# HGRN phase: separate hand-offs for the decay-scaled keys and the decay-scaled queries between the scalar, vector and tensor engines

A Trainium2 kernel in raw Bass, reviewed for correctness before it was run.

## The reference

~~~python
import math, functools
import jax, jax.numpy as jnp
from jax import lax
import numpy as np
D_MODEL = 1024
BATCH = 1
SEQ = 1024
DEPTH = 1
DEC_BATCH = 8
DEC_SEQ = 4
PAST_LEN = 4096
PAGE_SIZE = 128
HEAD_DIM = 64
ATT_WIDTH = D_MODEL // 2
ATT_HEADS = ATT_WIDTH // HEAD_DIM
ATT_BRANCHES = ((128, 1), (512, 4), (2048, 16))
ATT_WINDOW = max(w for w, _ in ATT_BRANCHES)
ATT_SCALE = HEAD_DIM ** -0.5
HGRN_WIDTH = D_MODEL // 2
HGRN_DK = 128
HGRN_DV = 128
HGRN_HEADS = HGRN_WIDTH // HGRN_DK
HGRN_CHUNK = 64
MIX_WIDTH = ATT_WIDTH + HGRN_WIDTH
IN_SPLITS = (ATT_WIDTH, ATT_WIDTH, ATT_WIDTH, HGRN_WIDTH, HGRN_WIDTH, HGRN_WIDTH, HGRN_WIDTH)
IN_COLS = sum(IN_SPLITS)
N_KEYS = 128
N_EXPERTS = N_KEYS * N_KEYS
PEER_HEADS = 8
PEER_DKEY = 256
PEER_TOPK = 16
PEER_BLOCK = 128
EPS = 1e-6
kernel_name = "hybrid_dilated_attn_hgrn2_peer_step"
def rmsnorm(x, w):
    xf = x.astype(jnp.float32)
    y = xf * lax.rsqrt(jnp.mean(xf * xf, axis=-1, keepdims=True) + EPS)
    return (y * w.astype(jnp.float32)).astype(x.dtype)
def dilated_branch_prompt(q, k, v, dil, steps):
    B, S, H, Dh = q.shape
    L = S // dil
    nb = -(-L // steps)
    Lp = nb * steps
    def to_blocks(t):
        t = t.reshape(B, L, dil, H, Dh).transpose(0, 2, 1, 3, 4)
        t = jnp.pad(t, ((0, 0), (0, 0), (0, Lp - L), (0, 0), (0, 0)))
        return t.reshape(B, dil, nb, steps, H, Dh)
    def with_prev(t):
        prev = jnp.pad(t[:, :, :-1], ((0, 0), (0, 0), (1, 0), (0, 0), (0, 0), (0, 0)))
        return jnp.concatenate([prev, t], axis=3)
    qb, kb, vb = to_blocks(q), to_blocks(k), to_blocks(v)
    kw, vw = with_prev(kb), with_prev(vb)
    s = jnp.einsum('brnqhd,brnkhd->brnhqk', qb, kw, preferred_element_type=jnp.float32)
    a = jnp.arange(steps)[:, None]
    c = jnp.arange(2 * steps)[None, :]
    dist = steps + a - c
    blk = jnp.arange(nb)[:, None, None]
    valid = (dist >= 0) & (dist <= steps) & ((blk > 0) | (c >= steps))
    s = jnp.where(valid[:, None], s, -jnp.inf)
    m = jnp.max(s, axis=-1)
    p = jnp.exp(s - m[..., None])
    l = jnp.sum(p, axis=-1)
    acc = jnp.einsum('brnhqk,brnkhd->brnqhd', p, vw.astype(jnp.float32))
    def back(t):
        rest = t.shape[5:]
        t = t.reshape((B, dil, Lp, H) + rest)[:, :, :L]
        t = jnp.swapaxes(t, 1, 2)
        return t.reshape((B, S, H) + rest)
    return (back(jnp.swapaxes(m, 3, 4)), back(jnp.swapaxes(l, 3, 4)), back(acc))
def dilated_branch_sample(q, kk, vv, dil, steps, n_buf):
    T = q.shape[1]
    idx = n_buf + jnp.arange(T)[:, None] - jnp.arange(steps + 1)[None, :] * dil
    valid = idx >= 0
    idxc = jnp.maximum(idx, 0)
    kg = kk[:, idxc]
    vg = vv[:, idxc]
    s = jnp.einsum('bthd,btjhd->bthj', q, kg, preferred_element_type=jnp.float32)
    s = jnp.where(valid[None, :, None, :], s, -jnp.inf)
    m = jnp.max(s, axis=-1)
    p = jnp.exp(s - m[..., None])
    l = jnp.sum(p, axis=-1)
    acc = jnp.einsum('bthj,btjhd->bthd', p, vg.astype(jnp.float32))
    return m, l, acc
def combine_branches(parts):
    m = jnp.stack([p_[0] for p_ in parts])
    l = jnp.stack([p_[1] for p_ in parts])
    acc = jnp.stack([p_[2] for p_ in parts])
    w = jnp.exp(m - jnp.max(m, axis=0, keepdims=True))
    den = jnp.sum(w * l, axis=0)
    num = jnp.sum(w[..., None] * acc, axis=0)
    return num / den[..., None]
def attention_prompt(q, k, v):
    parts = [dilated_branch_prompt(q, k, v, d, w // d) for (w, d) in ATT_BRANCHES]
    out = combine_branches(parts).astype(q.dtype)
    keep = min(ATT_WINDOW, q.shape[1])
    return out, k[:, -keep:], v[:, -keep:]
def attention_sample(q, k, v, cache_k, cache_v):
    n_buf = cache_k.shape[1]
    kk = jnp.concatenate([cache_k.astype(k.dtype), k], axis=1)
    vv = jnp.concatenate([cache_v.astype(v.dtype), v], axis=1)
    parts = [dilated_branch_sample(q, kk, vv, d, w // d, n_buf) for (w, d) in ATT_BRANCHES]
    out = combine_branches(parts).astype(q.dtype)
    return out, kk[:, -n_buf:], vv[:, -n_buf:]
def hgrn2_scan(q, k, i, logf, S0):
    B, L, H, Dk = q.shape
    Dv = i.shape[-1]
    C = HGRN_CHUNK if L % HGRN_CHUNK == 0 else L
    n = L // C
    def chunks(t):
        return jnp.swapaxes(t.reshape(B, n, C, H, t.shape[-1]), 0, 1)
    causal = jnp.arange(C)[:, None] >= jnp.arange(C)[None, :]
    def step(S, inp):
        qc, kc, ic, gc = inp
        b = jnp.cumsum(gc, axis=1)
        inter = jnp.einsum('bchk,bhkv->bchv', qc * jnp.exp(b), S)
        diff = b[:, :, None] - b[:, None, :]
        decay = jnp.exp(jnp.where(causal[None, :, :, None, None], diff, -jnp.inf))
        A = jnp.einsum('bthk,btshk,bshk->bhts', qc, decay, kc)
        intra = jnp.einsum('bhts,bshv->bthv', A, ic)
        b_last = b[:, -1]
        S_new = jnp.exp(b_last)[..., None] * S + jnp.einsum(
            'bshk,bshv->bhkv', kc * jnp.exp(b_last[:, None] - b), ic)
        return S_new, inter + intra
    S_fin, o = lax.scan(step, S0, (chunks(q), chunks(k), chunks(i), chunks(logf)))
    o = jnp.swapaxes(o, 0, 1).reshape(B, L, H, Dv)
    return o, S_fin
def peer(xn, wq, sub_keys, u, v):
    B, T, D = xn.shape
    n = B * T
    xt = xn.reshape(n, D)
    half = PEER_DKEY // 2
    q = (xt @ wq).reshape(n, PEER_HEADS, PEER_DKEY).astype(jnp.float32)
    sk = sub_keys.astype(jnp.float32)
    s1 = jnp.einsum('nhd,hkd->nhk', q[..., :half], sk[:, 0])
    s2 = jnp.einsum('nhd,hkd->nhk', q[..., half:], sk[:, 1])
    v1, i1 = lax.top_k(s1, PEER_TOPK)
    v2, i2 = lax.top_k(s2, PEER_TOPK)
    cand = (v1[..., :, None] + v2[..., None, :]).reshape(n, PEER_HEADS, PEER_TOPK * PEER_TOPK)
    cidx = (i1[..., :, None] * N_KEYS + i2[..., None, :]).reshape(n, PEER_HEADS, PEER_TOPK * PEER_TOPK)
    sv, si = lax.top_k(cand, PEER_TOPK)
    e = jnp.take_along_axis(cidx, si, axis=-1)
    g = jax.nn.softmax(sv, axis=-1)
    pad = (-n) % PEER_BLOCK
    nb = (n + pad) // PEER_BLOCK
    xp = jnp.pad(xt, ((0, pad), (0, 0))).reshape(nb, PEER_BLOCK, D)
    ep = jnp.pad(e, ((0, pad), (0, 0), (0, 0))).reshape(nb, PEER_BLOCK, PEER_HEADS, PEER_TOPK)
    gp = jnp.pad(g, ((0, pad), (0, 0), (0, 0))).reshape(nb, PEER_BLOCK, PEER_HEADS, PEER_TOPK)
    def block(args):
        xb, eb, gb = args
        ue = u[eb]
        act = jax.nn.gelu(jnp.einsum('nd,nhkd->nhk', xb, ue, preferred_element_type=jnp.float32),
                          approximate=False)
        return jnp.einsum('nhk,nhkd->nd', (gb * act).astype(v.dtype), v[eb],
                          preferred_element_type=jnp.float32)
    y = lax.map(block, (xp, ep, gp)).reshape(nb * PEER_BLOCK, D)[:n]
    return y.reshape(B, T, D).astype(xn.dtype)
def layer(x, attn_fn, S0, lb, norm1_w, w_in, hgrn_norm_w, w_out, norm2_w,
          peer_wq, peer_sub_keys, peer_u, peer_v):
    B, T, _ = x.shape
    xn = rmsnorm(x, norm1_w)
    proj = xn @ w_in
    aq, ak, av, hq, hf, hi, hg = jnp.split(proj, list(np.cumsum(IN_SPLITS)[:-1]), axis=-1)
    att, k_state, v_state = attn_fn(
        aq.reshape(B, T, ATT_HEADS, HEAD_DIM) * ATT_SCALE,
        ak.reshape(B, T, ATT_HEADS, HEAD_DIM),
        av.reshape(B, T, ATT_HEADS, HEAD_DIM))
    f = lb + (1.0 - lb) * jax.nn.sigmoid(hf.astype(jnp.float32))
    hh = lambda t, d: t.reshape(B, T, HGRN_HEADS, d)
    o, S = hgrn2_scan(hh(jax.nn.silu(hq.astype(jnp.float32)), HGRN_DK),
                      hh(1.0 - f, HGRN_DK),
                      hh(hi.astype(jnp.float32), HGRN_DV),
                      hh(jnp.log(f), HGRN_DK),
                      S0)
    o = o * lax.rsqrt(jnp.mean(o * o, axis=-1, keepdims=True) + EPS) * hgrn_norm_w.astype(jnp.float32)
    o = o * jax.nn.silu(hh(hg.astype(jnp.float32), HGRN_DV))
    mix = jnp.concatenate([att.reshape(B, T, ATT_WIDTH),
                           o.reshape(B, T, HGRN_WIDTH).astype(x.dtype)], axis=-1)
    h = x + mix @ w_out
    h = h + peer(rmsnorm(h, norm2_w), peer_wq, peer_sub_keys, peer_u, peer_v)
    return h, k_state, v_state, S
def setup_inputs(seed: int = 0) -> dict:
    key = jax.random.key(seed)
    ks = jax.random.split(key, 20)
    f32 = jnp.float32
    win_buf = min(ATT_WINDOW, PAST_LEN)
    nrm = lambda k, shape, s: jax.random.normal(k, shape, f32) * s
    return {
        "x_prompt": nrm(ks[0], (BATCH, SEQ, D_MODEL), 1.0),
        "x_sample": nrm(ks[1], (DEC_BATCH, DEC_SEQ, D_MODEL), 1.0),
        "cache_k_win": nrm(ks[2], (DEPTH, DEC_BATCH, win_buf, ATT_HEADS, HEAD_DIM), 1.0),
        "cache_v_win": nrm(ks[3], (DEPTH, DEC_BATCH, win_buf, ATT_HEADS, HEAD_DIM), 1.0),
        "state_hgrn": nrm(ks[4], (DEPTH, DEC_BATCH, HGRN_HEADS, HGRN_DK, HGRN_DV), 0.5),
        "norm1_w": 1.0 + nrm(ks[5], (DEPTH, D_MODEL), 0.02),
        "w_in": nrm(ks[6], (DEPTH, D_MODEL, IN_COLS), D_MODEL ** -0.5),
        "hgrn_norm_w": 1.0 + nrm(ks[7], (DEPTH, HGRN_DV), 0.02),
        "hgrn_lb_logits": nrm(ks[8], (DEPTH + 1, HGRN_WIDTH), 0.1),
        "w_out": nrm(ks[9], (DEPTH, MIX_WIDTH, D_MODEL), MIX_WIDTH ** -0.5),
        "norm2_w": 1.0 + nrm(ks[10], (DEPTH, D_MODEL), 0.02),
        "peer_wq": nrm(ks[11], (DEPTH, D_MODEL, PEER_HEADS * PEER_DKEY), D_MODEL ** -0.5),
        "peer_sub_keys": nrm(ks[12], (DEPTH, PEER_HEADS, 2, N_KEYS, PEER_DKEY // 2), (PEER_DKEY // 2) ** -0.5),
        "peer_u": nrm(ks[13], (DEPTH, N_EXPERTS, D_MODEL), D_MODEL ** -0.5),
        "peer_v": nrm(ks[14], (DEPTH, N_EXPERTS, D_MODEL), 0.5),
        "norm_f_w": 1.0 + nrm(ks[15], (D_MODEL,), 0.02),
    }
def reference(x_prompt, x_sample, cache_k_win, cache_v_win, state_hgrn, norm1_w, w_in,
              hgrn_norm_w, hgrn_lb_logits, w_out, norm2_w, peer_wq, peer_sub_keys,
              peer_u, peer_v, norm_f_w):
    lb_all = jnp.cumsum(jax.nn.softmax(hgrn_lb_logits.astype(jnp.float32), axis=0), axis=0)
    hp, hs = x_prompt, x_sample
    kp, vp, sp, ksm, vsm, ssm = [], [], [], [], [], []
    for l in range(DEPTH):
        w = (norm1_w[l], w_in[l], hgrn_norm_w[l], w_out[l], norm2_w[l],
             peer_wq[l], peer_sub_keys[l], peer_u[l], peer_v[l])
        S0p = jnp.zeros((hp.shape[0], HGRN_HEADS, HGRN_DK, HGRN_DV), jnp.float32)
        hp, k_, v_, s_ = layer(hp, attention_prompt, S0p, lb_all[l], *w)
        kp.append(k_); vp.append(v_); sp.append(s_.astype(x_prompt.dtype))
        attn_s = functools.partial(attention_sample, cache_k=cache_k_win[l], cache_v=cache_v_win[l])
        hs, k_, v_, s_ = layer(hs, attn_s, state_hgrn[l].astype(jnp.float32), lb_all[l], *w)
        ksm.append(k_); vsm.append(v_); ssm.append(s_.astype(state_hgrn.dtype))
    y_prompt = rmsnorm(hp, norm_f_w)
    y_sample = rmsnorm(hs, norm_f_w)
    return (y_prompt, y_sample, jnp.stack(kp), jnp.stack(vp), jnp.stack(sp),
            jnp.stack(ksm), jnp.stack(vsm), jnp.stack(ssm))
_drawn_inputs = setup_inputs
def setup_inputs(seed=0):
    import zlib
    import numpy as np
    out = dict(_drawn_inputs(seed))
    spreads = {}
    factors = {}
    for name, (base, spread) in spreads.items():
        noise = np.random.default_rng([zlib.crc32(name.encode()), seed]).standard_normal(out[name].shape)
        drawn = base * np.exp(spread * noise) if base else spread * noise
        out[name] = __import__('jax').numpy.asarray(drawn.astype(out[name].dtype))
    for name, factor in factors.items():
        out[name] = (out[name] * factor).astype(out[name].dtype)
    return out
~~~

## The kernel before

This version passed the check below.

Parts that the change does not touch are left out, as marked.

~~~python
from contextlib import ExitStack
import concourse.bass as bass
from concourse import mybir
F32 = mybir.dt.float32
F16 = mybir.dt.float16
I32 = mybir.dt.int32
U32 = mybir.dt.uint32
ALU = mybir.AluOpType
ACT = mybir.ActivationFunctionType
AX = mybir.AxisListType
P = 128
D = 1024
DC = D // P
SEQ = 1024
SB, ST = 8, 4
NS = SB * ST
T = SEQ + NS
TT = SEQ // P
SL = 352
NSL = T // SL
H, DH = 8, 64
G, DK = 4, 128
NB = 2048
EPS = 1e-6
EXPERTS = 16384
PH, PK, TOPK = 8, 128, 16
LOWEST = -3.0e38
NSPARSE = 384
NRECENT = 512
NKEY = NSPARSE + NRECENT
NCOL = NKEY + NS
CH = 32
NCH = SEQ // CH
FQ, FK, FHQ, FHF, FHG = range(5)
# ... lines 35 to 39 left out
WORDS = 52880
XH0 = WORDS - DC * T
PRODUCTS = ((0, 0), (0, 1), (1, 0))
W_SCALE = 16.0
H_SCALE = 16.0
CREDIT = 2
SHIFT = (NB - ST) // 4
SHIFTS = 2 * SB * 4
PER = 4
# ... lines 49 to 56 left out
def build(nc, x):
    with ExitStack() as whole:
        arena = whole.enter_context(nc.sbuf_tensor("arena", [P, WORDS], F32))
        psum = whole.enter_context(nc.psum_tensor("psum", [P, 8, 512], F32))
        consts = whole.enter_context(nc.sbuf_tensor("consts", [P, 288], F32))
# ... lines 62 to 80 left out
        kv_out = whole.enter_context(nc.semaphore("kv_out"))
        done = whole.enter_context(nc.semaphore("windows_shifted"))
        loaded = [whole.enter_context(nc.semaphore(f"expert_loaded{k}")) for k in range(PER)]
# ... lines 84 to 90 left out
def project_in(nc, x, m, kv_out):
    psum, xn, feat, at = m["psum"], m["xn"], m["feat"], m["at"]
    parts = xn.bitcast(F16).rearrange("p c (k t) -> p c k t", k=2)
    with ExitStack() as c:
        sem = lambda n: c.enter_context(nc.semaphore(n))
# ... lines 96 to 153 left out
        def _(act):
# ... lines 155 to 164 left out
            for s in range(NSL):
                last = act.activation(rstd[:, s * SL:(s + 1) * SL], psum[:, s, 0:SL], ACT.Sqrt,
                                      bias=m["eps"], scale=1.0 / D)
            last.then_inc(rms_ready, 1)
            for q in range(DC):
# ... lines 170 to 274 left out
def attend_prompt(nc, x, m, kv_out):
    psum, at, arena = m["psum"], m["at"], m["arena"]
    with ExitStack() as c:
        sem = lambda n: c.enter_context(nc.semaphore(n))
# ... lines 279 to 304 left out
        PAIRS = 2
        BLOCKS = PAIRS * 2 * TT
        TILES = PAIRS * TT
# ... lines 308 to 310 left out
        PIECES = before[-1]
        SPARE = 4
# ... lines 313 to 348 left out
                                                probs[:, n % 2, k * P:(k + 1) * P], m["ident"])
                        last.then_inc(piece_ready, 1)
                def values(n):
                    pair, half, i = n // (2 * TT), n % 2, tile[n]
                    pe.wait_ge(piece_copied, turns * PIECES + before[n + 1] + SPARE)
                    pe.sem_inc(settled["pe"], 1)
                    pe.wait_ge(out_copied, turns * TILES + n // 2 + 1)
                    pe.sem_inc(settled["pe"], 1)
                    for k in range(i + 1):
                        last = pe.matmul(psum[:, 6 + n // 2 % 2, 64 * half:64 * half + 64],
                                         turned[:, n % 2, k * P:(k + 1) * P],
                                         arena[:, bass.ds(V0 + k * 512 + turns * (PAIRS * P) + pair * P + 64 * half, 64)],
                                         start=k == 0, stop=k == i)
                    last.then_inc(values_ready, 1)
                def turn_out(t):
                    pe.wait_ge(out_scaled, turns * TILES + t + 1)
                    pe.transpose(psum[:, 6 + t % 2, P:2 * P], out_tok[:, t % 2, :], m["ident"]).then_inc(out_turned, 1)
                scores(0)
                for n in range(BLOCKS):
                    if n + 1 < BLOCKS:
                        scores(n + 1)
                    turn(n)
                    if n >= 1:
                        values(n - 1)
                    if n >= 3 and n % 2 == 1:
                        turn_out(n // 2 - 1)
                values(BLOCKS - 1)
                turn_out(TILES - 1)
        @block.vector
        def _(dve):
            dve.sem_inc(scores_read, 2)
            dve.wait_ge(bias_loaded, 16)
            with dve.Fori(0, H // 2 // PAIRS) as turns:
                def add_bias(n):
                    width = (tile[n] + 1) * P
                    dve.wait_ge(scores_ready, turns * BLOCKS + n + 1)
                    dve.sem_inc(settled["dve"], 1)
                    dve.wait_ge(piece_copied, turns * PIECES + SPARE + (before[n - 1] if n else -pieces[-1]))
                    dve.sem_inc(settled["dve"], 1)
                    scores = psum[:, 2 * (n % 2):2 * (n % 2) + 2, :].rearrange("p a b -> p (a b)")
                    dve.tensor_tensor_reduce(probs[:, n % 2, 0:width], scores[:, 0:width],
                                             bias[:, SEQ - width:SEQ], 1.0, LOWEST, ALU.add, ALU.max,
                                             top[:, n % 2, :]).then_inc(scores_read, 1)
                    dve.drain()
                    dve.tensor_scalar(neg_top[:, n % 2, :], top[:, n % 2, :], -1.0, None,
                                      ALU.mult).then_inc(max_ready, 1)
                def scale_out(t):
                    dve.wait_ge(values_ready, turns * BLOCKS + 2 * t + 4)
                    dve.sem_inc(settled["dve"], 1)
                    dve.reciprocal(inv[:, t % 2, :], total[:, t % 2, :])
                    dve.drain()
                    dve.tensor_tensor(out_tok[:, t % 2, :].rearrange("p (h d) -> p h d", h=2),
                                      psum[:, 6 + t % 2, 0:P].rearrange("p (h d) -> p h d", h=2),
                                      inv[:, t % 2, :].unsqueeze(2).broadcast_to([P, 2, 64]),
                                      ALU.mult).then_inc(out_scaled, 1)
                for n in range(BLOCKS):
                    add_bias(n)
                    if n >= 3 and n % 2 == 1:
                        scale_out(n // 2 - 1)
                scale_out(TILES - 1)
        @block.scalar
        def _(act):
            act.sem_inc(piece_copied, SPARE)
            act.sem_inc(out_copied, 2)
            act.sem_inc(values_ready, 2)
            with act.Fori(0, H // 2 // PAIRS) as turns:
                def exps(n):
                    width = (tile[n] + 1) * P
                    act.wait_ge(max_ready, turns * BLOCKS + n + 1)
                    act.activation(probs[:, n % 2, 0:width], probs[:, n % 2, 0:width], ACT.Exp,
                                   bias=neg_top[:, n % 2, :],
                                   accum_out=total[:, n // 2 % 2, n % 2:n % 2 + 1]).then_inc(exp_ready, 1)
                def copy_pieces(n):
                    width = (tile[n] + 1) * P
                    act.wait_ge(values_ready, turns * BLOCKS + n + 1)
                    act.sem_inc(settled["act"], 1)
                    for b in range(pieces[n]):
                        s, e = 512 * b, min(width, 512 * b + 512)
                        act.wait_ge(piece_ready, turns * PIECES + before[n] + b + 1)
                        act.copy(turned[:, n % 2, s:e],
                                 psum[:, 4 + (before[n] + b) % 2, 0:e - s]).then_inc(piece_copied, 1)
                def copy_out(t):
                    pair, i = divmod(t, TT)
                    act.wait_ge(out_turned, turns * TILES + t + 1)
                    act.sem_inc(settled["act"], 1)
                    act.copy(arena[:, bass.ds(XT0 + i * P + pair * T + turns * (PAIRS * T), P)],
                             psum[:, 6 + t % 2, P:2 * P]).then_inc(out_copied, 1)
                for n in range(BLOCKS):
                    exps(n)
                    if n >= 1:
                        copy_pieces(n - 1)
                    if n >= 4 and n % 2 == 0:
                        copy_out(n // 2 - 2)
                copy_pieces(BLOCKS - 1)
                copy_out(TILES - 2)
                copy_out(TILES - 1)
def hgrn(nc, x, m):
    psum, at, feat, mix, hi = m["psum"], m["at"], m["feat"], m["mix"], m["hi"]
    GT = 4 * T
    with ExitStack() as c:
        sem = lambda n: c.enter_context(nc.semaphore(n))
        q, b, gate = feat[:, FHQ, :, :], feat[:, FHF, :, :], feat[:, FHG, :, :]
        word = W0
        k = mix[:, 4:8, :]
        ek = at(word, G, T); word += GT
        causal = at(word, P); word += P
        causal_s = at(word, NS); word += NS
        only = at(word, SB); word += SB
        hnorm = at(word, 1); word += 1
        carry = at(word, G, NCH + 1); word += G * (NCH + 1)
        carry_s = at(word, 2, G * SB).rearrange("p a (g b) -> p a g b", g=G); word += 2 * G * SB
        state = at(word, 4, G, P); word += 4 * G * P
        sum_state = at(word, 2, G, P); word += 2 * G * P
        masked = at(word, G, P); word += G * P
        assert word <= WORDS, word
        mean = ek[:, 0, :]
        eq = at(F0, G, T)
        state_s = at(F0 + GT, G, SB * P).rearrange("p g (b v) -> p g b v", b=SB)
        k_tok = at(V0, 9, 512)
        hi_only = m["arena"][0:NS, W0:W0 + SB * 512].rearrange("p (b n) -> p b n", b=SB)
        loaded = sem("hgrn_loaded")
        step_act = sem("hgrn_act")
        step_dve = sem("hgrn_dve")
        turn_ready = sem("hgrn_turn_ready")
        turn_copied = sem("hgrn_turn_copied")
        pair_ready = sem("hgrn_pair_ready")
        masked_ready = sem("hgrn_masked_ready")
        masked_used = sem("hgrn_masked_used")
        update_ready = sem("hgrn_update_ready")
        update_read = sem("hgrn_update_read")
        state_ready = sem("hgrn_state_ready")
        out_ready = sem("hgrn_out_ready")
        out_copied = sem("hgrn_out_copied")
        squared = sem("hgrn_squared")
        scaled = sem("hgrn_scaled")
        stored = sem("hgrn_stored")
        block = c.enter_context(nc.Block())
        @block.sync
        def _(sp):
            for dst, name in ((causal, "causal"), (causal_s[0:NS], "causal_s"), (only[0:NS], "only"),
                              (hnorm, "hgrn_norm"), (state_s, "state")):
                sp.dma_start(dst, x[name]).then_inc(loaded, 16)
            sp.wait_ge(step_dve, 4)
            sp.dma_start(x["hgrn_p"], sum_state[:, NCH % 2]).then_inc(stored, 16)
            sp.dma_start(x["hgrn_s"], state_s).then_inc(stored, 16)
            sp.wait_ge(stored, 32)
        @block.scalar
        def _(act):
            act.wait_ge(step_dve, 1)
            act.activation(ek, eq, ACT.Exp, scale=-1.0)
            act.drain()
            act.activation(eq, eq, ACT.Exp)
            act.activation(carry[:, :, 1:], carry[:, :, 1:], ACT.Exp)
            act.activation(carry_s, carry_s, ACT.Exp).then_inc(step_act, 1)
            for t in range(9):
                rows = P if t < TT else NS
                act.wait_ge(turn_ready, t + 1)
                act.copy(k_tok[0:rows, t, :], psum[0:rows, t % 2, :]).then_inc(turn_copied, 1)
            for n in range(NCH):
                if n >= 1:
                    act.wait_ge(update_read, G * n)
                if n >= 4:
                    act.wait_ge(out_ready, n - 3)
                for g in range(G):
                    last = act.activation(state[:, n % 4, g, :], sum_state[:, n % 2, g, :], ACT.Copy,
                                          scale=carry[:, g, n:n + 1])
                last.then_inc(state_ready, 1)
            act.wait_ge(step_dve, 5)
            act.activation(mean, mean, ACT.Sqrt).then_inc(step_act, 1)
        @block.tensor
        def _(pe):
            pe.wait_ge(step_dve, 2)
            for t in range(9):
                rows = P if t < TT else NS
                if t >= 2:
                    pe.wait_ge(turn_copied, t - 1)
                for g in range(G):
                    last = pe.transpose(psum[0:rows, t % 2, g * P:(g + 1) * P], k[:, g, t * P:t * P + rows],
                                        m["ident"])
                last.then_inc(turn_ready, 1)
            pe.wait_ge(turn_copied, 9)
            def pairs_and_updates(t):
                tok = slice(t * P, (t + 1) * P)
                if t >= 1:
                    pe.wait_ge(masked_ready, t)
                for g in range(G):
                    last = pe.matmul(psum[:, 2, g * P:(g + 1) * P], k[:, g, tok], q[:, g, tok],
                                     start=True, stop=True)
                last.then_inc(pair_ready, 1)
                for j in range(4):
                    if t >= 1:
                        pe.wait_ge(update_read, G * (4 * t + j - 3))
                    rows = slice(CH * j, CH * j + CH)
                    for g in range(G):
                        last = pe.matmul(psum[:, 4 + j, g * P:(g + 1) * P], k_tok[rows, t, g * P:(g + 1) * P],
                                         hi[rows, t, g * P:(g + 1) * P], start=True, stop=True)
                    last.then_inc(update_ready, 1)
            pairs_and_updates(0)
            for t in range(TT):
                if t + 1 < TT:
                    pairs_and_updates(t + 1)
                pe.wait_ge(masked_ready, t + 1)
                if t >= 1:
                    pe.wait_ge(out_copied, t)
                for g in range(G):
                    last = pe.matmul(psum[:, 3, g * P:(g + 1) * P], hi[:, t, g * P:(g + 1) * P], masked[:, g, :],
                                     start=g == 0, stop=False, skip_group_check=True)
                last.then_inc(masked_used, 1)
                for j in range(4):
                    n = 4 * t + j
                    pe.wait_ge(state_ready, n + 1)
                    for g in range(G):
                        last = pe.matmul(psum[:, 3, g * P + CH * j:g * P + CH * j + CH], state[:, n % 4, g, :],
                                         q[:, g, n * CH:n * CH + CH], start=False, stop=j == 3,
                                         skip_group_check=True)
                    last.then_inc(out_ready, 1)
            tok = slice(SEQ, T)
            pe.wait_ge(masked_ready, TT)
            for g in range(G):
                last = pe.matmul(psum[0:NS, 2, g * NS:(g + 1) * NS], k[:, g, tok], q[:, g, tok],
                                 start=True, stop=True)
            last.then_inc(pair_ready, 1)
            pe.wait_ge(masked_ready, TT + 1)
            pe.wait_ge(out_copied, TT)
            for g in range(G):
                pe.matmul(psum[:, 3, g * NS:(g + 1) * NS], hi[0:NS, TT, g * P:(g + 1) * P],
                          masked[0:NS, g, 0:NS], start=g == 0, stop=False, skip_group_check=True)
            pe.wait_ge(step_dve, 3)
            for g in range(G):
                for s in range(SB):
                    last = pe.matmul(psum[:, 3, g * NS + ST * s:g * NS + ST * s + ST], state_s[:, g, s, :],
                                     q[:, g, SEQ + ST * s:SEQ + ST * s + ST], start=False, stop=s == SB - 1,
                                     skip_group_check=True)
            last.then_inc(out_ready, 1)
            for n in range(2 * G):
                g, half = divmod(n, 2)
                if n < 4:
                    pe.wait_ge(update_read, 4 * NCH)
                else:
                    pe.wait_ge(update_read, 4 * NCH + n - 3)
                last = pe.matmul(psum[:, 4 + n % 4, :].rearrange("p (b v) -> p b v", b=4),
                                 k_tok[0:NS, TT, g * P:(g + 1) * P],
                                 hi_only[:, 4 * half:4 * half + 4, g * P:(g + 1) * P], start=True, stop=True)
                last.then_inc(update_ready, 1)
            pe.wait_ge(squared, 1)
            pe.wait_ge(update_read, G * NCH + 2 * G)
            for s in range(NSL):
                for g in range(G):
                    last = pe.matmul(psum[32 * g:32 * g + 32, 4 + s, 0:SL], m["ones"][:, 0:32],
                                     eq[:, g, s * SL:(s + 1) * SL], start=True, stop=True)
            last.then_inc(turn_ready, 1)
            pe.wait_ge(step_dve, 6)
            for g in range(G):
                if g >= 2:
                    pe.wait_ge(scaled, g - 1)
                for s in range(NSL):
                    last = pe.matmul(psum[:, 4 * (g % 2) + s, 0:SL], masked[:, g, :],
                                     mean[:, s * SL:(s + 1) * SL], start=True, stop=True)
                last.then_inc(turn_ready, 1)
        @block.vector
        def _(dve):
            dve.wait_ge(loaded, 16 * 5)
            mid, mid_s = CH // 2 - 1, ST // 2 - 1
            chunks = b[:, :, 0:SEQ].rearrange("p g (n c) -> p g n c", c=CH)
            chunks_s = b[:, :, SEQ:T].rearrange("p g (n c) -> p g n c", c=ST)
            for g in range(G):
                dve.tensor_tensor(eq[:, g, 0:SEQ].rearrange("p (n c) -> p n c", c=CH), chunks[:, g],
                                  chunks[:, g, :, mid:mid + 1].broadcast_to([P, NCH, CH]), ALU.subtract)
                dve.tensor_tensor(eq[:, g, SEQ:T].rearrange("p (n c) -> p n c", c=ST), chunks_s[:, g],
                                  chunks_s[:, g, :, mid_s:mid_s + 1].broadcast_to([P, SB, ST]), ALU.subtract)
            dve.drain()
            ends = eq[:, :, 0:SEQ].rearrange("p g (n c) -> p g n c", c=CH)[:, :, :, CH - 1]
            ends_s = eq[:, :, SEQ:T].rearrange("p g (n c) -> p g n c", c=ST)[:, :, :, ST - 1]
            dve.tensor_copy(carry[:, :, NCH], ends[:, :, NCH - 1])
            dve.memset(carry[:, :, 0], 1.0)
            dve.tensor_tensor(carry[:, :, 1:NCH], ends[:, :, 0:NCH - 1], chunks[:, :, 1:NCH, mid], ALU.add)
            dve.tensor_copy(carry_s[:, 0], chunks_s[:, :, :, mid_s])
            dve.tensor_copy(carry_s[:, 1], ends_s)
            dve.drain()
            dve.tensor_scalar(eq, eq, 40.0, -40.0, ALU.min, ALU.max)
            dve.drain().then_inc(step_dve, 1)
            dve.wait_ge(step_act, 1)
            dve.tensor_tensor(k, k, ek, ALU.mult)
            dve.tensor_tensor(q, q, eq, ALU.mult)
            dve.memset(sum_state[:, 0], 0.0)
            dve.drain().then_inc(step_dve, 1)
            def copy_out(t):
                dve.wait_ge(out_ready, 4 * t + 4)
                dve.tensor_copy(mix[:, 4:8, t * P:(t + 1) * P],
                                psum[:, 3, :].rearrange("p (g t) -> p g t", g=G)).then_inc(out_copied, 1)
            for t in range(TT):
                dve.wait_ge(pair_ready, t + 1)
                if t >= 1:
                    dve.wait_ge(masked_used, t)
                dve.tensor_tensor(masked, psum[:, 2, :].rearrange("p (g t) -> p g t", g=G),
                                  causal.unsqueeze(1).broadcast_to([P, G, P]), ALU.mult).then_inc(masked_ready, 1)
                for j in range(4):
                    n = 4 * t + j
                    dve.wait_ge(update_ready, n + 1)
                    if n >= 1:
                        dve.wait_ge(update_read, G * n)
                        dve.wait_ge(state_ready, n)
                    for g in range(G):
                        dve.scalar_tensor_tensor(out=sum_state[:, (n + 1) % 2, g, :], in0=sum_state[:, n % 2, g, :],
                                                 scalar=carry[:, g, n:n + 1], in1=psum[:, 4 + j, g * P:(g + 1) * P],
                                                 op0=ALU.mult, op1=ALU.add).then_inc(update_read, 1)
                if t >= 1:
                    copy_out(t - 1)
            copy_out(TT - 1)
            dve.wait_ge(update_read, G * NCH)
            for g in range(G):
                final = sum_state[:, NCH % 2, g, :]
                dve.tensor_scalar(final, final, carry[:, g, NCH:NCH + 1], None, ALU.mult)
            dve.wait_ge(masked_used, TT)
            dve.wait_ge(pair_ready, TT + 1)
            dve.tensor_tensor(masked[0:NS, :, 0:NS], psum[0:NS, 2, 0:P].rearrange("p (g t) -> p g t", g=G),
                              causal_s[0:NS].unsqueeze(1).broadcast_to([NS, G, NS]), ALU.mult).then_inc(masked_ready, 1)
            dve.tensor_tensor(state_s, state_s, carry_s[:, 0].unsqueeze(3).broadcast_to([P, G, SB, P]), ALU.mult)
            for s in range(SB):
                dve.tensor_scalar(hi_only[:, s, :], hi[0:NS, TT, :], only[0:NS, s:s + 1], None, ALU.mult)
            dve.drain().then_inc(step_dve, 1)
            dve.wait_ge(out_ready, 4 * TT + 1)
            dve.tensor_copy(mix[:, 4:8, SEQ:T],
                            psum[:, 3, 0:P].rearrange("p (g t) -> p g t", g=G)).then_inc(out_copied, 1)
            for n in range(2 * G):
                g, half = divmod(n, 2)
                dve.wait_ge(update_ready, NCH + n + 1)
                dve.tensor_tensor(state_s[:, g, 4 * half:4 * half + 4, :], state_s[:, g, 4 * half:4 * half + 4, :],
                                  psum[:, 4 + n % 4, :].rearrange("p (b v) -> p b v", b=4),
                                  ALU.add).then_inc(update_read, 1)
            dve.drain()
            dve.tensor_tensor(state_s, state_s, carry_s[:, 1].unsqueeze(3).broadcast_to([P, G, SB, P]), ALU.mult)
            dve.drain().then_inc(step_dve, 1)
            dve.tensor_tensor(eq, mix[:, 4:8, :], mix[:, 4:8, :], ALU.mult)
            for g in range(G):
                dve.tensor_copy(masked[:, g, :], m["ident"][:, 32 * g:32 * g + 1].broadcast_to([P, P]))
            dve.drain().then_inc(squared, 1)
            dve.scalar_tensor_tensor(out=mix[:, 4:8, :], in0=mix[:, 4:8, :], scalar=hnorm, in1=gate,
                                     op0=ALU.mult, op1=ALU.mult)
            dve.wait_ge(turn_ready, 10)
            dve.tensor_scalar(mean.rearrange("p (k n) -> p k n", k=NSL), psum[:, 4:4 + NSL, 0:SL], 1.0 / DK, EPS,
                              ALU.mult, ALU.add)
            dve.drain().then_inc(step_dve, 1)
            dve.wait_ge(step_act, 2)
            dve.reciprocal(mean, mean)
            dve.drain().then_inc(step_dve, 1)
            for g in range(G):
                dve.wait_ge(turn_ready, 10 + g + 1)
                o = mix[:, 4 + g, :].rearrange("p (k n) -> p k n", k=NSL)
                dve.tensor_tensor(o, o, psum[:, 4 * (g % 2):4 * (g % 2) + NSL, 0:SL], ALU.mult).then_inc(scaled, 1)
            dve.wait_ge(scaled, G)
def attend_sample(nc, x, m):
    psum, at, feat, mix = m["psum"], m["at"], m["feat"], m["mix"]
    KT = NKEY // P
    ROUND = 4
    with ExitStack() as c:
        sem = lambda n: c.enter_context(nc.semaphore(n))
        word = W0
        q_apart = at(word, 4 * SB, NS).rearrange("p (c b) r -> p c b r", c=4); word += 4 * SB * NS
        k_new = at(word, 4, NS); word += 4 * NS
        bias = at(word, 2, NCOL); word += 2 * NCOL
        probs = at(word, 2, NCOL); word += 2 * NCOL
        turned = at(word, KT + 1, P); word += (KT + 1) * P
        out_tok = at(word, 512); word += 512
        top = at(word, 2, 1); neg_top = at(word + 2, 2, 1); total = at(word + 4, 2, 1); inv = at(word + 6, 2, 1)
        word += 8
        keys = [at(word, 4, NKEY), at(F0, 4, NKEY)]
        vals = [at(word + 4 * NKEY, KT, 512), at(F0 + 4 * NKEY, KT, 512)]
        assert word + 4 * NKEY + KT * 512 <= WORDS
        f, k, silus = feat[:, FHF, :, :], mix[:, 4:8, :], (feat[:, FHQ, :, :], feat[:, FHG, :, :])
        word = F0 + 4 * NKEY + KT * 512
        resets = at(word, T); word += T
        logits = at(word, 2, G); word += 2 * G
        lbt = at(word, 8, G); word += 8 * G
        assert word <= F0 + 8 * T
        decay_act = sem("decay_act")
        decay_dve = sem("decay_dve")
        constants_loaded = sem("sample_constants_loaded")
        keys_loaded = [sem(f"keys_loaded{i}") for i in range(2)]
        vals_loaded = [sem(f"vals_loaded{i}") for i in range(2)]
        zeroed = sem("q_zeroed")
        new_ready = sem("new_ready")
        keys_used = sem("keys_used")
        vals_used = sem("vals_used")
        max_ready = sem("sample_max_ready")
        exp_ready = sem("sample_exp_ready")
        probs_ready = sem("sample_probs_ready")
        turn_ready = sem("sample_turn_ready")
        turn_copied = sem("sample_turn_copied")
        out_read = sem("sample_out_read")
        out_turned = sem("sample_out_turned")
        out_done = sem("sample_out_done")
        block = c.enter_context(nc.Block())
        @block.sync
        def _(sp):
            sp.dma_start(bias, x["bias_sample"]).then_inc(constants_loaded, 16)
            def load_keys(b):
                if b >= 2:
                    sp.wait_ge(keys_used, b - 1)
                sp.dma_start(keys[b % 2], x["keys_feat"][b]).then_inc(keys_loaded[b % 2], 16)
            def load_vals(b):
                if b >= 2:
                    sp.wait_ge(vals_used, b - 1)
                sp.dma_start(vals[b % 2], x["vals_tok"][b]).then_inc(vals_loaded[b % 2], 16)
            load_keys(0)
            sp.wait_ge(new_ready, 9)
            sp.dma_start(logits, x["lb_logits"]).then_inc(constants_loaded, 16)
            sp.dma_start(resets, x["resets"]).then_inc(constants_loaded, 16)
            load_keys(1)
            load_keys(2)
            load_keys(3)
            load_vals(0)
            load_vals(1)
            for b in range(ROUND, SB):
                load_keys(b)
            for b in range(2, SB):
                load_vals(b)
        @block.gpsimd
        def _(pool):
            pool.memset(q_apart, 0.0).then_inc(zeroed, 1)
            pool.tensor_copy(k_new, feat[:, FK, :, SEQ:T]).then_inc(new_ready, 1)
        @block.tensor
        def _(pe):
            def scores(b):
                rows = slice(32 * (b % ROUND), 32 * (b % ROUND) + 32)
                bank = 2 * (b // ROUND)
                pe.wait_ge(keys_loaded[b % 2], 16 * (b // 2 + 1))
                for (k0, k1, where) in ((0, 512, bank), (512, NKEY, bank + 1)):
                    for q in range(4):
                        pe.matmul(psum[rows, where, 0:k1 - k0], q_apart[:, q, b, :], keys[b % 2][:, q, k0:k1],
                                  start=q == 0, stop=q == 3)
                for q in range(4):
                    last = pe.matmul(psum[rows, bank + 1, NKEY - 512:NCOL - 512], q_apart[:, q, b, :], k_new[:, q, :],
                                     start=q == 0, stop=q == 3)
                last.then_inc(keys_used, 1)
            def turn(r):
                pe.wait_ge(probs_ready, r + 1)
                if r >= 1:
                    pe.wait_ge(turn_copied, 2 * r)
                for k in range(KT + 1):
                    cols = P if k < KT else NS
                    last = pe.transpose(psum[0:cols, 4 + k // 4, (k % 4) * P:(k % 4 + 1) * P],
                                        probs[:, r, k * P:k * P + cols], m["ident"])
                last.then_inc(turn_ready, 1)
            def values(b):
                r, col = b // ROUND, 32 * (b % ROUND)
                pe.wait_ge(turn_copied, 2 * r + 2)
                pe.wait_ge(vals_loaded[b % 2], 16 * (b // 2 + 1))
                out = psum[col:col + 32, 6 + r, :]
                for k in range(KT):
                    pe.matmul(out, turned[:, k, col:col + 32], vals[b % 2][:, k, :], start=k == 0, stop=False)
                last = pe.matmul(out, turned[0:NS, KT, col:col + 32], m["v"][0:NS, TT, :], start=False, stop=True)
                last.then_inc(vals_used, 1)
            def turn_out(r):
                pe.wait_ge(out_read, r + 1)
                for q in range(4):
                    last = pe.transpose(psum[:, 2 * r, q * P:(q + 1) * P], out_tok[:, q * P:(q + 1) * P], m["ident"])
                last.then_inc(out_turned, 1)
            pe.wait_ge(new_ready, 9)
            for b in range(SB):
                scores(b)
            for r in range(2):
                turn(r)
                for b in range(ROUND * r, ROUND * r + ROUND):
                    values(b)
                turn_out(r)
        @block.vector
# ... lines 816 to 881 left out
        def _(act):
            def exps(r):
                act.wait_ge(max_ready, r + 1)
                act.activation(probs[:, r, :], probs[:, r, :], ACT.Exp, bias=neg_top[:, r, :],
                               accum_out=total[:, r, :]).then_inc(exp_ready, 1)
            def copy_turned(r):
# ... lines 888 to 894 left out
            act.wait_ge(decay_dve, 1)
            act.activation(lbt[:, 1:3, :], lbt[:, 1:3, :], ACT.Exp).then_inc(decay_act, 1)
            act.activation(f, f, ACT.Sigmoid).then_inc(decay_act, 1)
            act.wait_ge(decay_dve, 2)
# ... lines 899 to 906 left out
def project_out(nc, x, m):
    psum, at, arena, mix = m["psum"], m["at"], m["arena"], m["mix"]
    x_hi, x_lo = m["x_hi"], m["x_lo"]
    HALVES = 2 * PH
    with ExitStack() as c:
        sem = lambda n: c.enter_context(nc.semaphore(n))
# ... lines 913 to 1115 left out
        def _(act):
            for t in range(9):
# ... lines 1118 to 1121 left out
                act.activation(ms[0:rows, t:t + 1], ms[0:rows, t:t + 1], ACT.Sqrt, bias=m["eps"][0:rows],
                               scale=1.0 / D).then_inc(rms_ready, 1)
                act.wait_ge(turn_ready, t + 1)
                for b in range(2):
# ... lines 1126 to 1135 left out
def expert_inputs(nc, x, m, windows_shifted, expert_loaded):
    psum, at = m["psum"], m["at"]
    x_hi, x_lo = m["x_hi"], m["x_lo"]
    STEPS = 14
    LAST = PK - STEPS * TT
    GSTEPS = 8
    GROUP = 4
    assert STEPS % 2 == 0 and LAST >= STEPS
    with ExitStack() as c:
        sem = lambda n: c.enter_context(nc.semaphore(n))
# ... lines 1146 to 1194 left out
        GROUPS = P // GROUP
        PER_STEP = GROUPS // GSTEPS
        FIRST_GATES = STEPS - GSTEPS
        STORES = 4
# ... lines 1199 to 1457 left out
        def _(act):
# ... lines 1459 to 1469 left out
            def step(t, s, rows):
# ... lines 1471 to 1483 left out
                act.activation(acts[:, s % 2, :].rearrange("p (k n) -> p k n", k=NSL),
                               psum[:, 3 * (s % 2):3 * (s % 2) + 3, 0:SL], ACT.Gelu,
                               scale=1.0 / W_SCALE).then_inc(gelu_done, 1)
                if s == FIRST_GATES - 2:
                    act.wait_ge(gate_ready, t + 1)
                    act.activation(gate[0:rows], gate[0:rows], ACT.Exp).then_inc(exp_done, 1)
            with act.Fori(0, TT) as t:
                for s in range(STEPS):
# ... lines 1492 to 1494 left out
def expert_outputs(nc, x, m, windows_shifted, loaded):
    psum, at = m["psum"], m["at"]
    GROUPS = PK // PER
    with ExitStack() as c:
        sem = lambda n: c.enter_context(nc.semaphore(n))
# ... lines 1500 to 1645 left out
        def _(act):
# ... lines 1647 to 1659 left out
            for t in range(9):
# ... lines 1661 to 1664 left out
                act.activation(ms[0:rows, t:t + 1], ms[0:rows, t:t + 1], ACT.Sqrt, bias=m["eps"][0:rows],
                               scale=1.0 / D).then_inc(rms_ready, 1)
def log_count(distance):
    import numpy as np
# ... lines 1669 to 1702 left out
def kernel(**inputs):
# ... lines 1704 to 1744 left out
    x = {k: nc.dram_tensor(f"in_{k}", v.shape, mybir.dt.from_np(v.dtype), kind="ExternalInput").ap()
         for k, v in arrays.items()}
    x.update({k: nc.dram_tensor(f"out_{k}", s, F32, kind="ExternalOutput").ap() for k, s in outs.items()})
    scratch = {"h": (T, D), "scores": (P, 9, 2 * PH * PK), "acts": (PK, P, T), "gates": (PK, P, T)}
    x.update({k: nc.dram_tensor(f"scratch_{k}", s, F32, kind="Internal").ap() for k, s in scratch.items()})
# ... lines 1750 to 1768 left out
~~~

## The change

The change aims to shorten the start of the HGRN phase. The scalar engine signals as soon as the negative exponential `ek` is ready, so the vector engine can scale the keys while the scalar engine computes the positive exponential and the carries. A new semaphore, `keys_scaled`, lets the tensor engine begin the nine key transposes before the queries are scaled. The tensor engine takes the older `step_dve` 2 wait only before the first matmul that needs `q`.

~~~diff
--- before.py
+++ after.py
@@ -468,8 +468,9 @@
         hi_only = m["arena"][0:NS, W0:W0 + SB * 512].rearrange("p (b n) -> p b n", b=SB)
         loaded = sem("hgrn_loaded")
         step_act = sem("hgrn_act")
         step_dve = sem("hgrn_dve")
+        keys_scaled = sem("hgrn_keys_scaled")
         turn_ready = sem("hgrn_turn_ready")
         turn_copied = sem("hgrn_turn_copied")
         pair_ready = sem("hgrn_pair_ready")
         masked_ready = sem("hgrn_masked_ready")
@@ -494,9 +495,9 @@
             sp.wait_ge(stored, 32)
         @block.scalar
         def _(act):
             act.wait_ge(step_dve, 1)
-            act.activation(ek, eq, ACT.Exp, scale=-1.0)
+            act.activation(ek, eq, ACT.Exp, scale=-1.0).then_inc(step_act, 1)
             act.drain()
             act.activation(eq, eq, ACT.Exp)
             act.activation(carry[:, :, 1:], carry[:, :, 1:], ACT.Exp)
             act.activation(carry_s, carry_s, ACT.Exp).then_inc(step_act, 1)
@@ -516,9 +517,9 @@
             act.wait_ge(step_dve, 5)
             act.activation(mean, mean, ACT.Sqrt).then_inc(step_act, 1)
         @block.tensor
         def _(pe):
-            pe.wait_ge(step_dve, 2)
+            pe.wait_ge(keys_scaled, 1)
             for t in range(9):
                 rows = P if t < TT else NS
                 if t >= 2:
                     pe.wait_ge(turn_copied, t - 1)
@@ -526,8 +527,9 @@
                     last = pe.transpose(psum[0:rows, t % 2, g * P:(g + 1) * P], k[:, g, t * P:t * P + rows],
                                         m["ident"])
                 last.then_inc(turn_ready, 1)
             pe.wait_ge(turn_copied, 9)
+            pe.wait_ge(step_dve, 2)
             def pairs_and_updates(t):
                 tok = slice(t * P, (t + 1) * P)
                 if t >= 1:
                     pe.wait_ge(masked_ready, t)
@@ -628,8 +630,10 @@
             dve.tensor_scalar(eq, eq, 40.0, -40.0, ALU.min, ALU.max)
             dve.drain().then_inc(step_dve, 1)
             dve.wait_ge(step_act, 1)
             dve.tensor_tensor(k, k, ek, ALU.mult)
+            dve.drain().then_inc(keys_scaled, 1)
+            dve.wait_ge(step_act, 2)
             dve.tensor_tensor(q, q, eq, ALU.mult)
             dve.memset(sum_state[:, 0], 0.0)
             dve.drain().then_inc(step_dve, 1)
             def copy_out(t):
@@ -688,9 +692,9 @@
             dve.wait_ge(turn_ready, 10)
             dve.tensor_scalar(mean.rearrange("p (k n) -> p k n", k=NSL), psum[:, 4:4 + NSL, 0:SL], 1.0 / DK, EPS,
                               ALU.mult, ALU.add)
             dve.drain().then_inc(step_dve, 1)
-            dve.wait_ge(step_act, 2)
+            dve.wait_ge(step_act, 3)
             dve.reciprocal(mean, mean)
             dve.drain().then_inc(step_dve, 1)
             for g in range(G):
                 dve.wait_ge(turn_ready, 10 + g + 1)
~~~

## The check

The check is the build for the chip, then a run in the instruction-level simulator with its race detector on. The run must end, and the outputs must be finite and agree with the reference within bounds. The ways it can end:

A. it passes
B. a data race: two accesses to the same memory (SBUF, PSUM or DRAM) that nothing orders, a PSUM bank conflict among them
C. a semaphore race: a wait that different increments can meet, or an increment or clear that is not ordered with a wait and can change what the wait sees
D. deadlock or hang: instructions wait on each other for ever, whether the build finds the cycle, the simulator stops, or the run times out
E. NaN or inf turns up in an output or on the way
F. wrong values: finite, but they differ from the reference by more than the check allows
G. a read of memory that was never written or still holds another tile's data, or an access out of bounds
H. the build refuses the kernel: no space, an operand or instruction that the hardware rules do not allow, or a check of the builder such as low-precision accumulation
I. the chip stops the program with an error

## The review, before the run

The change splits one hand-off into two. The question is everything the old hand-off carried: `k`, `q`, `eq`, `ek`, `carry`, `carry_s` and `sum_state[:, 0]`.

**`sum_state[:, 0]`: least trusted.**
- The vector engine writes it with `dve.memset(sum_state[:, 0], 0.0)`, between `q * eq` and the drain that raises `step_dve` to 2.
- Its first reader is the scalar engine's n = 0 trip: `act.activation(state[:, n % 4, g, :], sum_state[:, n % 2, g, :], ACT.Copy, ...)`.
- That trip has no wait of its own. `update_read` is waited for only when n >= 1, and `out_ready` only when n >= 4.
- Before the change the order was transitive. The memset led to `step_dve` 2, the tensor engine's first wait, the transposes, `turn_ready` and the scalar engine's nine `wait_ge(turn_ready, t + 1)`.
- Now the transposes start from `pe.wait_ge(keys_scaled, 1)`, which is raised before the memset is issued. The tensor engine's `step_dve` 2 wait comes after the last `turn_ready` increment of that loop.
- The scalar engine's only earlier vector-engine wait is `step_dve` 1, also before the memset. The new `dve.wait_ge(step_act, 2)` runs from scalar to vector, so it does not help.
- Hence the memset and the n = 0 read (4 × 128 columns) have no happens-before edge.

**Timing of that pair.** The query multiply covers 4 × 1056 = 4224 fp32 elements, about 4.4 µs at one element per cycle of 0.96 GHz. The 512-element memset adds about 0.5 µs plus overhead. Against it stand nine 512-column PSUM copies, each a little under 0.6 µs, plus transposes. The two paths are of similar length. A run may still read zeros, but only by timing, which a race detector does not accept as order.

**`ek` and `k`: safe.** The `ek` Exp carries `.then_inc(step_act, 1)`, and the vector engine waits for 1 before `k * ek`. A drain precedes `keys_scaled`, and the tensor engine waits for it before reading `k`.

**`eq` and `q`: safe.** The scalar engine drains between reading `eq` for `ek` and overwriting it. The vector engine's clamp is ordered by `step_dve` 1. The vector engine reads the exponentiated `eq` only after `step_act` 2, which comes from `carry_s`, later on the same engine. The tensor engine reads `q` first in `pairs_and_updates(0)`, after its moved `step_dve` 2 wait.

**`carry`, `carry_s`: safe.** The scalar engine reads its own `carry` results after its `turn_ready` waits, which the tensor engine raises after waiting for the scalar engine's later `turn_copied` increments. Column 0 is written by the vector engine before `step_dve` 1. Vector-engine reads come after `step_act` 2.

**Semaphore counts.**
- `step_act` is incremented by `ek`, by `carry_s` and by Sqrt, for a total of 3. All come from one engine in order, and the waits are 1, 2 and 3. The late wait was raised to 3 accordingly.
- `step_dve` still runs 1 to 6 with unchanged positions.
- `keys_scaled` has one increment and one wait.
- There is no cycle: `step_act` 2 needs only `step_dve` 1, and `keys_scaled` needs only `step_act` 1.

**PSUM: safe.** The transposes use banks 0 and 1 with the same `turn_copied` back-pressure. The vector engine touches no PSUM during the newly overlapped span.

**Overlays: safe.** `hi_only` lies over `ek` but is written by the same vector engine long after its `ek` read, with drains between. `k_tok` at `V0` is unaffected by the earlier start, and `eq` at `F0` is a different region.

**Numerics and shapes.** The arithmetic, clamp and layouts are unchanged. If the read won the race, stale arena words would enter `state[:, 0]`. The prompt outputs would then be wrong, but the unordered pair comes first.

A wait of the scalar engine on `step_dve` 2 before the state loop would close the gap; no such line exists.

Chances: A 9%, B 84%, C 2%, D 1%, E 1%, F 1%, G 1%, H 1%, I 0%.

Forecast: B.

## The result

The version failed with a data race.

~~~text
RaceCondition: Single-core race (core 0)
READ(arena) without proper synchronization with prior op WRITE(arena) which is DVE instruction #457, but this READ is only synchronized with DVE instructions through #455.
Prior Instruction I-5001 : DVE Memset out=[dt.float32@arena_set+45421:[[52880, 128], [1, 512]]] mode=Const constant=0 
Current Instruction I-4248 : ACT Activation out=[dt.float32@arena_set+43373:[[52880, 128], [1, 128]]] in=[dt.float32@arena_set+45421:[[52880, 128], [1, 128]], 0, dt.float32@arena_set+43177:[[52880, 128], [1, 1]], 0] func=ActivationFunctionType.Copy 
~~~

## The repair

A later version passed the same check. Against the failing version:

~~~diff
--- before.py
+++ after.py
@@ -624,23 +624,23 @@
             dve.tensor_copy(carry[:, :, NCH], ends[:, :, NCH - 1])
             dve.memset(carry[:, :, 0], 1.0)
             dve.tensor_tensor(carry[:, :, 1:NCH], ends[:, :, 0:NCH - 1], chunks[:, :, 1:NCH, mid], ALU.add)
             dve.tensor_copy(carry_s[:, 0], chunks_s[:, :, :, mid_s])
             dve.tensor_copy(carry_s[:, 1], ends_s)
             dve.drain()
             dve.tensor_scalar(eq, eq, 40.0, -40.0, ALU.min, ALU.max)
             dve.drain().then_inc(step_dve, 1)
             dve.wait_ge(step_act, 1)
+            dve.memset(sum_state[:, 0], 0.0)
             dve.tensor_tensor(k, k, ek, ALU.mult)
             dve.drain().then_inc(keys_scaled, 1)
             dve.wait_ge(step_act, 2)
             dve.tensor_tensor(q, q, eq, ALU.mult)
-            dve.memset(sum_state[:, 0], 0.0)
             dve.drain().then_inc(step_dve, 1)
             def copy_out(t):
                 dve.wait_ge(out_ready, 4 * t + 4)
                 dve.tensor_copy(mix[:, 4:8, t * P:(t + 1) * P],
                                 psum[:, 3, :].rearrange("p (g t) -> p g t", g=G)).then_inc(out_copied, 1)
             for t in range(TT):
                 dve.wait_ge(pair_ready, t + 1)
                 if t >= 1:
                     dve.wait_ge(masked_used, t)
~~~

## Which parts matter

Each of these was run through the same check:

- only the part of the repair at lines 633 to 633 (from `dve.tensor_tensor(k, k, ek, ALU.mult)`) of the failing version: failed with a data race, as before
- only the part of the repair at lines 637 to 637 (from `dve.memset(sum_state[:, 0], 0.0)`) of the failing version: gave wrong values ("output 0 (1, 1024, 1024): relative error 6.016e-02 (under 2e-2 is asked for); farthest at (0, 8, 112): -0.5449616312980652 for -2.7404725551605225 / output 1 (8, 4, 1024): relative error 2.742e-06 (under 2e-2 is asked for); farthest at (6, 2, 744): 3.6302621364593506 for 3.630281686782837 / output 2 (1, 1, 1024, 8, 64): relative error 2.315e-06 (under 2e-2 is asked for); farthest at (0, 0, 642, 3, 56): -3.525606155395508 for -3.5256316661834717")

## Why

**The fault.** The first state buffer, `sum_state[:, 0]`, is zeroed by the vector engine with `dve.memset(sum_state[:, 0], 0.0)`. The scalar engine reads it in the state loop, with `act.activation(state[:, n % 4, g, :], sum_state[:, n % 2, g, :], ACT.Copy,` and `scale=carry[:, g, n:n + 1])`. At n = 0 that loop waits for nothing: `update_read` is waited for only if n >= 1 and `out_ready` only if n >= 4.

Before the change the order was borrowed from a chain through a third engine:

- The memset came before the drain that raises `step_dve` to 2.
- The tensor engine waited for `step_dve` 2 before its nine rounds of transposes.
- Each round raised `turn_ready`, and the scalar engine waited for all nine before the state loop.

The change replaced the head of that chain by `pe.wait_ge(keys_scaled, 1)`. `keys_scaled` is raised by the drain straight after `dve.tensor_tensor(k, k, ek, ALU.mult)`. The query multiply and the memset come after that drain. The `pe.wait_ge(step_dve, 2)` moved below the last transpose, so none of the nine `turn_ready` increments that the scalar engine waits for carries it any more. The scalar engine's own earlier wait, `act.wait_ge(step_dve, 1)`, also lies before the memset. `dve.wait_ge(step_act, 2)` orders scalar before vector, which is the wrong direction.

**The message.** By the `at(word, ...)` layout, `carry` takes 4 × 33 = 132 words and `carry_s` takes 64, then `state` takes 2048. The scale operand at 43177 plus 196 gives 43373, the output address. Adding 2048 gives 45421, the input address. So the read is `sum_state[:, 0, 0, :]` scaled by `carry[:, 0, 0:1]` into `state[:, 0, 0, :]`, which is n = 0, g = 0. The write is the 512-word memset at 45421. "only synchronized with DVE instructions through #455" fits the key multiply as #455, the query multiply as #456 and the memset as #457. That reading assumes waits and drains are not numbered, which nothing shown states.

**The repair.** It moves the memset above the key multiply, so it precedes the drain that raises `keys_scaled`. The chain is then memset, drain, `keys_scaled`, transposes, `turn_ready`, state loop. This is a real order between write and read, so it cures the fault; it does not silence the check. The wait for `step_act` 2 before the query multiply, the split hand-off and the early transposes all stay.

Both halves are needed, and the runs of parts show it:

- With only the new memset at line 633, the old one at line 637 still writes after `keys_scaled`, and the check failed with a data race as before.
- With only the old memset removed, nothing zeroes the buffer. Output 0 had relative error 6.016e-02, farthest at token 8, inside the first chunk of 32. The printed errors of outputs 1 and 2 stayed between 2e-06 and 3e-06.

The `step_act` increments and the vector engine's waits for 2 and 3 neither cause nor close the missing order, and the repair leaves them alone.

**Not settled.** No run shows what the racing read would have returned. The removal run is a stronger disturbance than the race: there the vector engine's own running sum also started from old words, while in the failing version the memset precedes that sum on the same engine, with a drain between. A scalar-engine wait for `step_dve` 2 before the state loop would also supply the edge (not run).

## On a chip

It could do harm on a chip: the overview page of the Trainium skill says the engines run in parallel and synchronize only through semaphores, so the scalar engine may copy old arena words into `state` for n = 0, which the matmuls apply to the queries of prompt tokens 0 to 31. Whether the read would in fact overtake the memset is a matter of timing that no run shows.

## The review in hindsight

The review was right in cause and letter. The deciding step was to list everything the old hand-off had carried, not only the keys and queries, and to ask of each item who reads it first. For `sum_state[:, 0]` it then found that "That trip has no wait of its own", and that the tensor engine's `step_dve` 2 wait now follows the last `turn_ready` increment. The tool's message names exactly that pair.

It also refused to let the timing estimate of "similar length" stand in for an order, and put wrong values behind the race. The gap-closing line it offered, a scalar-engine wait for `step_dve` 2, differs from the repair that passed and was not run, but it follows the same missing edge.

## What to carry to other kernels

When one semaphore hand-off is split so that a consumer can start earlier, list every write that the old increment covered, small memsets included, and follow each to its first reader on every engine. An engine that waited only at the end of a chain through another engine can lose its order when that other engine's wait moves. Look hardest at the first trip of a loop whose waits begin at a later trip. If a write is moved ahead of the earlier signal, check that nothing still uses that memory at the new place, and remove the write from the old place too: here either half alone failed the check.
